# A change to a kernel

A Trainium2 kernel in raw Bass. Each change is traced through the code before it is run; then its result is given, and at the end why.

## The inputs

From the reference program:

~~~python
D_MODEL = 1024
BATCH = 1
SEQ = 512
DEPTH = 1
CHUNK = 64
D_MIX = D_MODEL
HEAD_DIM = 64
ATT_WIDTH = 3 * D_MIX // 8
ATT_HEADS = ATT_WIDTH // HEAD_DIM
ATT_PAST_CHUNKS = 8
ATT_BAND = (ATT_PAST_CHUNKS + 1) * CHUNK
REL_CLIP = 128
ML_WIDTH = 3 * D_MIX // 8
ML_HEADS = ML_WIDTH // HEAD_DIM
CONV_WIDTH = 4
GLA_WIDTH = D_MIX - ATT_WIDTH - ML_WIDTH
GLA_HEADS = 4
GLA_DV = GLA_WIDTH // GLA_HEADS
GLA_DK = GLA_DV // 2
GLA_KW = GLA_HEADS * GLA_DK
GLA_RANK = 16
GLA_TAU = 16.0
IN_SPLITS = (ATT_WIDTH, ATT_WIDTH, ATT_WIDTH, ATT_WIDTH,
             ML_WIDTH, ML_WIDTH, ML_WIDTH, ML_WIDTH, ML_HEADS, ML_HEADS, ML_WIDTH,
             GLA_KW, GLA_KW, GLA_WIDTH, GLA_RANK, GLA_WIDTH)
D_IN = sum(IN_SPLITS)
EPS = 1e-6
NEG = -1e30
MLA_HEADS = 8
QK_NOPE_DIM = 64
QK_ROPE_DIM = 32
QK_HEAD_DIM = QK_NOPE_DIM + QK_ROPE_DIM
V_HEAD_DIM = 64
Q_LORA_RANK = 256
KV_LORA_RANK = 128
ROPE_THETA = 10000.0
Q_BLOCK = 128
MLA_OUT = MLA_HEADS * V_HEAD_DIM
RWKV_HEADS = 8
def setup_inputs(seed=0):
    out = dict(first_inputs(seed))
    for name, value in second_inputs(seed + 1).items():
        if name != "x":
            out[name + "_2"] = value
    return out
def setup_inputs(seed=0):
    import zlib
    import numpy as np
    out = dict(_drawn_inputs(seed))
    spreads = {}
    factors = {'b_alpha': 2.772,
     'rel_bias': 7.004,
     'q_norm_g_2': 3.966,
     'kv_norm_g_2': 3.301,
     'mla_out_g_2': 4.472,
     'rwkv_w2_2': 8.0,
     'rwkv_a0_2': 4.002,
     'rwkv_a2_2': 4.034,
     'rwkv_k_k_2': 8.0,
     'rwkv_k_a_2': 5.991,
     'rwkv_gn_g_2': 6.605,
     'rwkv_gn_b_2': 7.302,
     'router_b_2': 3.964,
     'exp_b1_2': 8.0,
     'exp_b2_2': 6.427,
     'ln2_g_2': 2.809,
     'ln2_b_2': 2.863}
    for name, (base, spread) in spreads.items():
        noise = np.random.default_rng([zlib.crc32(name.encode()), seed]).standard_normal(out[name].shape)
        drawn = base * np.exp(spread * noise) if base else spread * noise
        out[name] = __import__('jax').numpy.asarray(drawn.astype(out[name].dtype))
    for name, factor in factors.items():
        out[name] = (out[name] * factor).astype(out[name].dtype)
    return out
~~~

## The kernel

This version passes the check below. Parts that the changes do not touch are left out, as marked.

~~~python
import math
from contextlib import ExitStack
import concourse.bass as bass
import concourse.mybir as mybir
import numpy as np
ALU = mybir.AluOpType
ACT = mybir.ActivationFunctionType
AX = mybir.AxisListType
F32 = mybir.dt.float32
BF16 = mybir.dt.bfloat16
F32R = mybir.dt.float32r
I32 = mybir.dt.int32
U32 = mybir.dt.uint32
P = 128
SEQ = 512
D = 1024
TT = SEQ // P
DT = D // P
NEG = -1e30
CHUNK = 64
HD = 64
AW = 384
AH = AW // HD
REL = 128
MW = 384
MH = MW // HD
# ... lines 27 to 35 left out
QL, KVL, ROPE, NOPE, VD = 256, 128, 32, 64, 64
QK = NOPE + ROPE
NH = 8
# ... lines 39 to 63 left out
        self.sem = nc.alloc_semaphore(name=name)
# ... lines 65 to 72 left out
        self.sem = nc.alloc_semaphore(name=name)
# ... lines 74 to 78 left out
class Core:
    def __init__(self, nc, ctx):
        self.nc = nc
        self.ctx = ctx
        self.banks = ctx.enter_context(nc.psum_tensor("banks", [P, NBANK, 512], F32))
# ... lines 84 to 89 left out
        self.ones = ctx.enter_context(nc.sbuf_tensor("ones", [P, P], F32))
# ... lines 91 to 133 left out
def projection(c, name, loads, units, beside=None, split=None, under_way=0):
# ... lines 135 to 147 left out
    def other(engine, who, at):
        for place, piece in (beside[who] if beside else ()):
            if place == at:
# ... lines 151 to 279 left out
def mixers(c, A, mod, b1_parts, unused_rows, y, vec, rows_in, ahead):
    nc = c.nc
    H = MH
    signals = []
    def own(name, step=1):
        signals.append(Signal(nc, "mix_" + name, step))
        return signals[-1]
    FEATURES, TOKENS = "features", "tokens"
    groups = [(FEATURES, ((3468, 256), (1536, 256))),
              (TOKENS, ((3724, 272), (3072, 12), (3996, 128))),
              (FEATURES, ((1792, 512),)),
              (TOKENS, ((2304, 384), (1152, 128))),
              (FEATURES, ((0, 512),)),
              (FEATURES, ((512, 256),)),
              (TOKENS, ((768, 384), (1280, 128))),
              (TOKENS, ((1408, 128), (2688, 384))),
              (TOKENS, ((3084, 384), (4124, 128)))]
    width = [sum(n for _, n in ranges) for _, ranges in groups]
    nbank = [TT if kind == TOKENS else w // P for (kind, _), w in zip(groups, width)]
    offset = [sum(nbank[:g]) for g in range(len(groups) + 1)]
    quarters = [(4 * g + q, g, q, b) for g in range(len(groups)) for q in range(4) for b in range(nbank[g])]
    first = [next(m for m, at in enumerate(quarters) if at[1] == g) for g in range(len(groups))]
# ... lines 302 to 307 stand in the diff
    NM = len(units)
    start = [sum((TT - i) * P for i in range(j)) for j in range(TT)]
    ml_step = {first[4] + 2 + (3 * i) // 2: i for i in range(NM + 4)}
    att_units = [(h, t) for h in range(AH) for t in range(TT)]
    NA = len(att_units)
    att_step = {first[7] + 1 + (5 * i) // 4: i for i in range(NA + 3)}
    conv_order = (0, 1, 3, 4, 2, 5)
    conv_at = [first[1] + 3, first[1] + 7, first[3] + 2, first[3] + 6, first[3] + 10, first[3] + 14]
    norms_at = first[7] + 4
    scale_at = {norms_at + 13 + t: t for t in range(TT)}
    gain_at = {norms_at + 17 + t: t for t in range(TT)}
    mo_at = {norms_at + 21 + t: t for t in range(TT)}
    gg_at, silu_early = norms_at + 25, {end - 2: (0, 1), end - 1: (2,)}
    half_pieces = [1, 3, 5, 7, 9, 11, 13, 15, 16, 17, 18, 19, 20, 22] + list(range(24, 34))
    half_at = {piece_at[n] + (1 if nbank[n // 4] == 2 else 2): i for i, n in enumerate(half_pieces)}
    gate_chain = range(gates_at + 9, gates_at + 15)
    part_at, at_m = {}, 0
    for m, i in sorted(half_at.items()):
        for kk in range(4):
            at_m = max(at_m + 1, m - 1 if i == 4 else m)
# ... lines 328 to 332 left out
    ml_pad_at = [next(m for m, i in ml_step.items() if i == max(TT * h - 2, 0)) for h in range(MH)]
# ... lines 334 to 356 left out
    g_turned, rank_ready, x_ready, logs_asked, logs_done = (own("gates_turned"), own("rank_copied"), own("alpha_ready"),
                                                            own("logs_asked"), own("logs_done"))
# ... lines 359 to 366 left out
    mo_ready, mo_taken = own("ml_out"), own("ml_out_taken")
# ... lines 368 to 372 left out
    ao_ready, ao_taken = own("att_out"), own("att_out_taken")
    gates_made, gated = own("gates_made"), own("gated")
    w_in, c_in, c_ready, summed = ([own(f"ada_{i}_in", 16) for i in range(2)], own("c_in", 16), own("silu_c"),
                                   own("ada_summed"))
    part_added = own("ada_part_added")
    row_in, row_done, row_stored = [own(f"ada_b_{i}_in", 16) for i in range(2)], own("mod_rows_done"), own("mod_stored", 16)
    with ExitStack() as ctx:
        def sb(name, shape, dt=F32):
            return ctx.enter_context(nc.sbuf_tensor(name, shape, dt))
# ... lines 382 to 385 left out
        ahead["place"] = nc.alloc_sbuf_tensor_at("enter_w_ahead", [P, len(ahead["landed"]), 2, 512], F32, offset=nc.sbuf_base)
        ahead["offset"] = nc.sbuf_base
        qk_m = sb("ml_qk", [P, 6, SEQ])
        v_m = sb("ml_v", [P, TT, MH, HD + 1])
        tok_a = sb("gla_tokens", [P, TT, 412])
        mo = sb("ml_gate", [P, TT, MW])
        room = Carve(sb("mixer_room", [P, 7680])[:])
        free_x = Carve(c.x[:].rearrange("p t d -> p (t d)"))
        v_a, tok_e, a_all = free_x(TT, AW), free_x(TT, 512), free_x(SEQ)
        a_row = a_all[0:H, :]
        qk_g, la, F, t1, t2 = room(2, SEQ), room(SEQ), room(SEQ), room(SEQ), room(SEQ)
        qm, ktok, at, st, rank = room(TT, GH, P), room(TT, P), room(2, SEQ), room(2, GW), room(SEQ)[0:RANK, :]
        room.at = 0
        qk_a, s_a, pT, bias, k_pad = room(6, SEQ), room(3, SEQ), room(2, SEQ), room(2, SEQ), room(2, SEQ)
        b1_room = ExitStack()
        b1 = b1_room.enter_context(nc.sbuf_tensor("expert_b", [P, 2 * FF // 4], F32))[:]
        b1_three = b1_room.enter_context(nc.sbuf_tensor("expert_b_parts", [P, 3, 2 * FF // 4], BF16))
        b1_room.close()
        ml_room = Carve(sb("ml_room", [P, 3072])[:])
        gi, gf, mt1, mt2, lf, m_row = (ml_room(SEQ)[0:H, :] for _ in range(6))
        ml_room.at = 0
        sd = ml_room(2, start[-1] + P)
        ml_room.at = 0
        ml_square, gla_square = ml_room(TT, MH, HD), ml_room(TT, GH, GDV)
        ml_room.at = 0
# ... lines 411 to 418 stand in the diff
        taps, bias_if = sb("conv_taps", [P, CONV, 6]), sb("bias_if", [H, 2])
        wa, ba = sb("w_alpha_s", [RANK, GKW]), sb("b_alpha_s", [P, 1])
        g_col, stat = sb("norm_col", [P, DT]), sb("mix_stat", [P, 2, TT])
        diff, into, outof, carry = (sb(name, [P, TT]) for name in ("gla_diff", "gla_into", "gla_outof", "gla_carry"))
        top, total, rinv = sb("att_top", [P, NA]), sb("att_total", [P, NA]), sb("att_rinv", [P, NA])
        w_m = vec[:, 0:4, :].rearrange("p r d -> p (r d)").rearrange("p (h k n) -> p h k n", h=2, k=4)
        acc, c_col = vec[:, 4, :].rearrange("p (q n) -> p q n", q=2), sb("c_col", [P, DT])
        xk = A["x"].rearrange("a (t p) d -> p (a t) d", p=P)
        w_src = A["w_in"].rearrange("a (k p) n -> p (a k) n", p=P)
        ada = A["ada_w_2"].rearrange("a (k p) n -> p (a k) n", p=P)
        mod_rows = mod.rearrange("(a n) -> a n", a=1)
        y_ml, y_gla = y[:, :, AW:AW + MW], y[:, :, AW + MW:D]
        by_head = lambda v, heads: v.rearrange("p t (h d) -> p t h d", h=heads)
        gv, q_g, k_g = tok_a[:, :, 0:GW], qk_g[:, 0, :], qk_g[:, 1, :]
        MID, CLAMP = P // 2 - 1, 40.0 * TAU
        by_tile = lambda v: v.rearrange("p (t s) -> p t s", t=TT)
        half_of = lambda h: slice((h % 2) * HD, (h % 2 + 1) * HD)
        rows = lambda h: slice(h * GDK, (h + 1) * GDK)
        tile = lambda t: slice(t * P, (t + 1) * P)
        with nc.Block("mixers") as block:
            @block.sync
            def _(sp):
# ... lines 441 to 474 left out
                        sp.wait_ge(go_ready.sem, TT)
                        load_bias(0)
                        load_bias(1)
                    if n in (32, 33, 35):
                        load_bias({32: 2, 33: 3, 35: 4}[n])
                load_bias(5)
                sp.wait_ge(mo_ready.sem, MH)
                for n, landed_ahead in enumerate(ahead["landed"]):
                    sp.dma_start(ahead["place"][:, n], ahead["sources"][n]).then_inc(landed_ahead.sem, 16)
            @block.gpsimd
            def _(pool):
                nc.gpsimd.memset(c.ident[:], 0.0)
                c.pool(pool, nc.gpsimd.memset(c.ones[:], 1.0))
                nc.gpsimd.affine_select(out=c.ident[:], in_=c.ident[:], compare_op=ALU.not_equal, fill=1.0,
                                        base=0, pattern=[[-1, P]], channel_multiplier=1).then_inc(ident_ready.sem, 1)
                def load_half(i):
                    q, half = divmod(i, 2)
                    if i >= 2:
                        pool.wait_ge(part_added.sem, 4 * (i - 1))
# ... lines 494 to 508 stand in the diff
                                        base=0, pattern=[[1, P]], channel_multiplier=-1)
                nc.gpsimd.affine_select(out=c.upper_strict[:], in_=c.upper_strict[:], compare_op=ALU.is_gt, fill=0.0,
                                        base=0, pattern=[[1, P]], channel_multiplier=-1)
                nc.gpsimd.affine_select(out=bound[:, 0:P], in_=bound[:, 0:P], compare_op=ALU.is_ge, fill=NEG,
                                        base=0, pattern=[[1, P]], channel_multiplier=-1).then_inc(filled.sem, 1)
                def mask_corner(h):
                    pool.wait_ge(bias_in[h % 2].sem, 16 * (h // 2 + 1))
                    nc.gpsimd.memset(bias[0:CHUNK, h % 2, SEQ - CHUNK:SEQ], NEG).then_inc(bias_ready.sem, 1)
                pool.wait_ge(x_in[TT - 1].sem, 16)
                load_half(0)
                load_row(0)
                load_row(1)
                for i in range(1, len(half_pieces)):
                    load_half(i)
                    if i >= 21:
                        mask_corner(i - 19)
                    if i % 2 == 0 and i >= 4:
                        store_row(i // 2 - 2)
                        load_row(i // 2)
# ... lines 528 to 536 left out
            def _(pe):
                taken = [None]
                def idle(out, n):
                    for _ in range(n):
                        nc.tensor.matmul(out, hn[:, 0, 0, 0:P], hn[:, 0, 0, 0:out.shape[-1]], start=True, stop=True)
                def own_last_bank(signal, n):
                    if taken[0] is not None:
                        pe.wait_ge(*taken[0])
                    taken[0] = (signal.sem, n)
# ... lines 546 to 556 left out
                            pe.wait_ge(evacuated.sem, offset[before[-1]] + b + 1)
                    for kk in range(2):
                        k = 2 * q + kk
                        for p, r in ((0, 1), (0, 0), (1, 0)):
                            w = parts[:, n % PLACES, p if kind == FEATURES else r, kk, :]
                            if kind == FEATURES:
                                left, right, out = w[:, b * P:(b + 1) * P], hn[:, r, k, :], c.banks[:, b, :]
                            else:
                                left, right, out = hn[:, p, k, tile(b)], w[:, 0:width[g]], c.banks[:, b, 0:width[g]]
                            last = nc.tensor.matmul(out, left, right, start=(k == 0 and r == 1), stop=(k == DT - 1 and p == 1))
                    if q == 3:
                        last.then_inc(products.sem, 1)
                    elif b == nbank[g] - 1:
                        last.then_inc(used.sem, 1)
                def turn_gates():
                    pe.wait_ge(evacuated.sem, offset[2])
                    for bank, at, n in ((4, GW, RANK), (5, GW + RANK, H), (6, GW + RANK + H, H)):
                        for t in range(TT):
                            last = nc.tensor.transpose(c.banks[0:n, bank, tile(t)], tok_a[:, t, at:at + n], c.ident[:])
                    last.then_inc(g_turned.sem, 1)
# ... lines 577 to 582 stand in the diff
                    pe.wait_ge(rows_ready.sem, 1)
                    idle(c.banks[:, 6, :], 11)
                    pe.wait_ge(exps_done.sem, 1)
                    for bank, x in ((5, mt2), (6, mt1)):
                        for t in range(TT):
                            last = nc.tensor.transpose(c.banks[:, bank, t * H:(t + 1) * H], x[:, tile(t)], c.ident[0:H, 0:H])
                    last.then_inc(cols_turned.sem, 1)
                def turn_keys():
                    idle(c.banks[:, 4, :], 4)
                    pe.wait_ge(scaled.sem, 1)
                    for t in range(TT):
                        last = nc.tensor.transpose(c.banks[:, 4, tile(t)], k_g[:, tile(t)], c.ident[:])
                    last.then_inc(k_turned.sem, 1)
# ... lines 596 to 602 stand in the diff
                    nc.tensor.matmul(c.banks[:, 4 + t % 2, :], k_g[:, tile(t)], qm[:, t].rearrange("p h s -> p (h s)"),
                                     start=True, stop=True).then_inc(gs_ready.sem, 1)
                    if t < TT - 1:
                        if t >= 1:
                            pe.wait_ge(state_ready.sem, t)
                        nc.tensor.matmul(c.banks[:, 6, 0:GW], ktok[:, t, :], gv[:, t, :], start=True, stop=True).then_inc(kv_ready.sem, 1)
                def gla_out(t):
                    pe.wait_ge(gs_masked.sem, t + 1)
                    if t >= 1:
                        pe.wait_ge(state_ready.sem, t)
                    own_last_bank(go_taken, t + 1)
                    for h in range(GH):
                        o = c.banks[:, 7, h * GDV:(h + 1) * GDV]
                        if t >= 1:
                            nc.tensor.matmul(o, qm[:, t, h, :], st[:, (t - 1) % 2, h * GDV:(h + 1) * GDV], start=True, stop=False)
                        last = nc.tensor.matmul(o, at[:, t % 2, tile(h)], gv[:, t, h * GDV:(h + 1) * GDV], start=(t == 0), stop=True)
                    last.then_inc(go_ready.sem, 1)
                def ml_scores(i):
                    h, j = units[i]
                    if i == 0:
# ... lines 623 to 633 left out
                def ml_out(h):
                    pe.wait_ge(evacuated.sem, offset[4])
                    pe.wait_ge(sd_ready.sem, TT * (h + 1))
                    own_last_bank(mo_taken, h + 1)
                    for t in range(TT):
                        for j in range(t + 1):
                            a = start[j] + (t - j) * P
                            last = nc.tensor.matmul(c.banks[:, 7, t * (HD + 1):(t + 1) * (HD + 1)], sd[:, h % 2, a:a + P],
                                                    v_m[:, j, h, :], start=(j == 0), stop=(j == t))
                    last.then_inc(mo_ready.sem, 1)
                def att_scores(i):
                    h, t = att_units[i]
                    if i == 0:
                        pe.wait_ge(evacuated.sem, offset[6])
                        pe.wait_ge(sd_ready.sem, NM)
                    if i >= 2:
                        pe.wait_ge(as_max.sem, i - 1)
                    pe.wait_ge(k_padded.sem, MH + h + 1)
                    nc.tensor.matmul(c.banks[:, 4 + i % 2, 0:(t + 1) * P], qk_a[:, h // 2, tile(t)],
                                     k_pad[:, h % 2, 0:(t + 1) * P], start=True, stop=True).then_inc(as_ready.sem, 1)
                def att_turn(i):
                    t = att_units[i][1]
                    if i >= 1:
                        pe.wait_ge(at_copied.sem, i)
                    idle(c.banks[:, 6, :], {0: 8, 11: 4}.get(i, 0))
                    pe.wait_ge(probs.sem, i + 1)
                    for b in range(t + 1):
                        last = nc.tensor.transpose(c.banks[:, 6, tile(b)], s_a[:, i % 3, tile(b)], c.ident[:])
# ... lines 662 to 680 stand in the diff
                        pe.wait_ge(normed.sem, t + 1)
                    else:
                        pe.wait_ge(last_normed.sem, 1)
                    for f in range(DT):
                        last = nc.tensor.transpose(c.banks[:, f, tile(t)], y[:, t, tile(f)], c.ident[:])
                        if t == TT - 1:
                            last.then_inc(turned_in.sem, 1)
                for m in range(stop_at):
                    if m < end:
                        quarter(*quarters[m])
                    if m == gates_at:
                        turn_gates()
                    if m == gates_at + 2:
                        alpha()
                    if m == cols_at:
                        pe.wait_ge(filled.sem, 1)
                        turn_cols()
                    if m == cols_at + 5:
                        turn_keys()
# ... lines 700 to 722 left out
                idle(c.banks[:, 4, :], 4)
            @block.scalar
            def _(act):
# ... lines 726 to 741 left out
                def evacuate(g, b):
# ... lines 743 to 750 left out
                    elif g == 3:
                        act.wait_ge(filled.sem, 1)
                        copied(v_m[:, b, :, 0:HD], bank[:, 0:MW].rearrange("p (h d) -> p h d", d=HD))
                        last = copied(y[:, b, 0:P], bank[:, MW:512], 0.5)
                    elif g == 4:
# ... lines 756 to 758 left out
                        last = copied(qk_a[:, b, :], bank, HD ** -0.5 if b < 3 else 1.0)
                    elif g == 5:
                        last = copied(qk_a[:, 4 + b, :], bank)
                    elif g == 6:
                        copied(v_a[:, b, :], bank[:, 0:AW])
# ... lines 764 to 771 left out
                def logs():
                    act.wait_ge(logs_asked.sem, 1)
                    nc.scalar.activation(mt2, mt1, ACT.Exp, scale=-1.0)
                    act.wait_ge(logs_asked.sem, 2)
# ... lines 776 to 793 left out
                def ml_take(h):
                    act.wait_ge(mo_ready.sem, h + 1)
                    o = c.banks[:, 7, 0:TT * (HD + 1)].rearrange("p (t d) -> p t d", t=TT)
                    copied(y_ml[:, :, h * HD:(h + 1) * HD], o[:, :, 0:HD])
                    copied(den[:, :, h], o[:, :, HD]).then_inc(mo_taken.sem, 1)
                def att_exp(i):
                    t = att_units[i][1]
                    act.wait_ge(as_max.sem, i + 1)
                    place = s_a[:, i % 3, 0:(t + 1) * P]
                    nc.scalar.activation(place, place, ACT.Exp, bias=top[:, i:i + 1], scale=-1.0,
                                         accum_out=total[:, i:i + 1]).then_inc(probs.sem, 1)
                def att_copy(i):
# ... lines 806 to 809 left out
                    copied(pT[:, i % 2, 0:(t + 1) * P], c.banks[:, 6, 0:(t + 1) * P]).then_inc(at_copied.sem, 1)
# ... lines 811 to 885 left out
            def _(dve):
# ... lines 887 to 895 left out
                    for i in range(3):
                        last = v.tensor_copy(b1_three[:, i, :], b1)
                        if i < 2:
                            c.dve(dve, last)
                            c.dve(dve, v.tensor_tensor(b1, b1, b1_three[:, i, :], ALU.subtract))
                    last.then_inc(b1_ready.sem, 1)
                def add_part(i, kk):
                    q, half = divmod(i, 2)
                    k, w, a = 4 * half + kk, w_m[:, half, kk, :], acc[:, q % 2, :]
                    if kk == 0:
                        dve.wait_ge(c_ready.sem, 1)
                        dve.wait_ge(w_in[half].sem, 16 * (q + 1))
                    if k == 0:
                        if q >= 2:
                            dve.wait_ge(summed.sem, q - 1)
                        last = v.tensor_scalar(a, w, c_col[:, k:k + 1], None, ALU.mult)
                    else:
                        dve.wait_ge(part_added.sem, 4 * i + kk)
                        last = v.scalar_tensor_tensor(out=a, in0=w, scalar=c_col[:, k:k + 1], in1=a, op0=ALU.mult, op1=ALU.add)
                    last.then_inc(part_added.sem, 1)
# ... lines 916 to 922 stand in the diff
                    dve.wait_ge(evacuated.sem, 3 + f if f < 2 else offset[2] + f - 1)
                    if i >= 2:
                        dve.wait_ge(conv_done.sem, i - 1)
                    c.dve(dve, v.tensor_scalar(o, x, taps[:, CONV - 1, f:f + 1], None, ALU.mult))
                    for back in range(1, CONV):
                        last = v.scalar_tensor_tensor(out=o[:, back:SEQ], in0=x[:, 0:SEQ - back],
                                                      scalar=taps[:, CONV - 1 - back, f:f + 1], in1=o[:, back:SEQ],
                                                      op0=ALU.mult, op1=ALU.add)
                        if back < CONV - 1:
                            c.dve(dve, last)
                    last.then_inc(conv_ready.sem, 1)
                def gate_rows():
                    dve.wait_ge(c.bias_stored.sem, 16)
                    dve.wait_ge(g_turned.sem, 1)
                    v.tensor_scalar(gi, c.banks[0:H, 5, :], bias_if[:, 0:1], None, ALU.add)
                    c.dve(dve, v.tensor_scalar(gf, c.banks[0:H, 6, :], bias_if[:, 1:2], None, ALU.add))
                def ask_gate_logs():
                    v.scalar_tensor_tensor(out=mt1, in0=gf, scalar=-1.0, in1=gf, op0=ALU.mult, op1=ALU.max)
                    v.tensor_scalar(lf, gf, 0.0, None, ALU.min).then_inc(logs_asked.sem, 1)
                def ask_alpha_logs():
# ... lines 943 to 945 left out
                    v.tensor_scalar(la, F, 0.0, None, ALU.min).then_inc(logs_asked.sem, 1)
                def take_logs():
                    dve.wait_ge(logs_asked.sem, 2)
# ... lines 949 to 951 left out
                def alpha_sums():
                    for t in range(TT):
                        last = v.tensor_tensor_scan(F[:, tile(t)], c.ones[:], la[:, tile(t)], 0.0, ALU.mult, ALU.add)
                    c.dve(dve, last)
                def gate_sums():
                    c.dve(dve, v.tensor_tensor_scan(gf, c.ones[0:H, 0:1].broadcast_to([H, SEQ]), lf, 0.0, ALU.mult, ALU.add))
# ... lines 958 to 1001 left out
                def zero_pads():
                    dve.wait_ge(go_ready.sem, TT)
                    dve.wait_ge(state_ready.sem, TT - 1)
                    v.memset(k_pad[HD:P, 0, :], 0.0)
                    c.dve(dve, v.memset(k_pad[0:HD, 1, :], 0.0))
# ... lines 1007 to 1011 left out
                def pad_att_keys(h):
                    dve.wait_ge(evacuated.sem, offset[6])
                    if h < 2:
                        dve.wait_ge(ms_ready.sem, TT * (MH - 2 + h + 1))
# ... lines 1016 to 1028 left out
                def decayed(i):
# ... lines 1030 to 1032 left out
                    if h >= 2 and j == 0:
                        dve.wait_ge(mo_ready.sem, h - 1)
                    v.scalar_tensor_tensor(out=sd[:, h % 2, start[j]:start[j] + SEQ - j * P], in0=c.banks[:, 5 + i % 2, j * P:SEQ],
                                           scalar=HD ** -0.5, in1=dec[:, i % 2, j * P:SEQ], op0=ALU.mult,
                                           op1=ALU.mult).then_inc(sd_ready.sem, 1)
                def att_mask(i):
                    h, t = att_units[i]
                    w = (t + 1) * P
                    if t == 0:
                        dve.wait_ge(bias_ready.sem, h + 1)
                    dve.wait_ge(as_ready.sem, i + 1)
                    if i >= 3:
                        dve.wait_ge(at_turned.sem, i - 2)
                    v.tensor_tensor_reduce(out=s_a[:, i % 3, 0:w], in0=c.banks[:, 4 + i % 2, 0:w], in1=bias[:, h % 2, SEQ - w:SEQ],
                                           scale=-1.0, scalar=3.0e38, op0=ALU.add, op1=ALU.min,
                                           accum_out=top[:, i:i + 1]).then_inc(as_max.sem, 1)
                def att_finish(i):
                    h, t = att_units[i]
                    dve.wait_ge(probs.sem, i + 1)
                    c.dve(dve, v.reciprocal(rinv[:, i:i + 1], total[:, i:i + 1]))
# ... lines 1053 to 1059 stand in the diff
                    pair = slice(2 * (step % 2), 2 * (step % 2) + 2)
                    if step == 0:
                        dve.wait_ge(mo_taken.sem, H)
                    if step < 2:
                        v.tensor_tensor(ml_square[:, pair], ml[:, pair], ml[:, pair], ALU.mult).then_inc(squared.sem, 1)
                    elif step < 4:
                        dve.wait_ge(squared.sem, step - 1)
                        v.tensor_reduce(ml_s[:, pair], ml_square[:, pair], AX.X, ALU.add)
                    elif step < 6:
                        v.tensor_tensor(gla_square[:, pair], gla[:, pair], gla[:, pair], ALU.mult).then_inc(squared.sem, 1)
                        if step == 5:
                            c.dve(dve, v.scalar_tensor_tensor(out=den[:], in0=den[:], scalar=-1.0, in1=den[:], op0=ALU.mult, op1=ALU.max))
                    elif step == 6:
                        dve.wait_ge(squared.sem, 3)
                        v.tensor_reduce(gla_s[:, pair], gla_square[:, pair], AX.X, ALU.add)
                        c.dve(dve, v.tensor_tensor(den[:], den[:], em_col[:], ALU.max))
                    elif step == 7:
                        dve.wait_ge(squared.sem, 4)
                        c.dve(dve, v.tensor_reduce(gla_s[:, pair], gla_square[:, pair], AX.X, ALU.add))
                        v.tensor_scalar(gla_s[:], gla_s[:], 1.0 / GDV, RMS_EPS, ALU.mult, ALU.add)
                        c.dve(dve, v.tensor_tensor(den[:], den[:], den[:], ALU.mult))
                    elif step == 8:
                        c.dve(dve, v.tensor_scalar(den[:], den[:], RMS_EPS, None, ALU.mult))
                        v.scalar_tensor_tensor(out=ml_s[:], in0=ml_s[:], scalar=1.0 / HD, in1=den[:], op0=ALU.mult,
# ... lines 1084 to 1088 left out
                def scale_tile(t):
                    ml, gla = by_head(y_ml, MH), by_head(y_gla, GH)
                    dve.wait_ge(inverse_done.sem, 1)
                    v.tensor_tensor(ml[:, t], ml[:, t], ml_s[:, t, :].unsqueeze(2).broadcast_to([P, MH, HD]), ALU.mult)
# ... lines 1093 to 1103 left out
                def open_gates(place, tanh):
                    return v.scalar_tensor_tensor(out=place, in0=tanh, scalar=1.0, in1=place, op0=ALU.add, op1=ALU.mult)
# ... lines 1106 to 1138 left out
                for m in range(stop_at):
# ... lines 1140 to 1177 left out
                    for h in range(1, MH):
# ... lines 1179 to 1233 left out
def joined(c, name, h, vec, before, after, done_with):
# ... lines 1235 to 1262 left out
    with ExitStack() as ctx:
        def sb(what, shape, dt=F32):
            return ctx.enter_context(nc.sbuf_tensor(name + "_" + what, shape, dt))
        if entering:
# ... lines 1267 to 1273 left out
            landing = lambda n: ahead["place"][:, n] if n < early else rest[:, n - early] if n < OUT else latent_landing[:, n - OUT]
# ... lines 1275 to 1283 left out
        with nc.Block(name) as block:
# ... lines 1285 to 1293 left out
            def _(sp):
# ... lines 1295 to 1303 left out
                if entering:
                    ahead_of = after["under_way"]
                    sp.wait_ge(products.sem, 2 * TT)
                    for n in range(4):
                        sp.dma_start(ahead_of["place"](n), ahead_of["piece"](n)).then_inc(ahead_of["landed"][n].sem, 16)
# ... lines 1309 to 1320 left out
            def _(pe):
# ... lines 1322 to 1350 left out
                def idle(bank, n):
                    for _ in range(n):
                        nc.tensor.matmul(c.banks[:, bank, :], yT[:, 0, 0, 0:P], yT[:, 0, 0, :], start=True, stop=True)
                def latents(t):
                    if t == 0:
                        idle(6, 7)
# ... lines 1357 to 1381 left out
                if entering:
# ... lines 1383 to 1387 left out
                    idle(4, 12)
# ... lines 1389 to 1452 left out
            def _(dve):
# ... lines 1454 to 1503 left out
                def centred(dst, t, cols, row):
                    return v.scalar_tensor_tensor(out=dst[:, t, cols], in0=wide[:, t, cols], scalar=mv[:, t, 0:1],
                                                  in1=row[:, cols], op0=ALU.subtract, op1=ALU.mult)
                def scaled(dst, src, t, cols, row):
                    return v.scalar_tensor_tensor(out=dst[:, t, cols], in0=src[:, t, cols], scalar=s_col[:, t:t + 1],
                                                  in1=row[:, cols], op0=ALU.mult, op1=ALU.add)
# ... lines 1510 to 1542 left out
def hybrid_then_moe(nc, A, out):
    with ExitStack() as ctx:
# ... lines 1545 to 1548 left out
        mod = nc.dram_tensor("mod_scratch", [6 * D], F32).ap()
# ... lines 1550 to 1555 left out
        with ExitStack() as entry:
            vec = entry.enter_context(nc.sbuf_tensor("enter_rows", [P, 5, D], F32))
# ... lines 1558 to 1581 left out
        room = c.far.enter_context(nc.sbuf_tensor("rwkv_room", [P, 6 * RSLOT], F32, side="right"))
# ... lines 1583 to 1588 left out
        vec = ctx.enter_context(nc.sbuf_tensor("final_vectors", [P, 3, D], F32))
# ... lines 1590 to 1606 left out
def second_pieces(nc, w_in, free):
# ... lines 1608 to 1611 left out
    def place(n):
# ... lines 1613 to 1617 left out
    return dict(piece=piece, place=place, offset=free + SECOND_LANDING,
                landed=[Signal(nc, f"second_weights_{i}_in", 16) for i in range(4)])
def second_projection(c, A, hT, lat, raw, qT, kT, v_tok, flat, small, later, under_way, done_with):
# ... lines 1621 to 1663 left out
    with ExitStack() as ctx:
        def sb(what, shape, dt=F32):
            return ctx.enter_context(nc.sbuf_tensor("second_" + what, shape, dt))
        assert nc.sbuf_base == under_way["offset"], (nc.sbuf_base, under_way["offset"])
        sb("landing_room", [P, RAWS, 2, 512])
        landing = under_way["place"]
# ... lines 1670 to 1686 left out
        with nc.Block("second_projection") as block:
# ... lines 1688 to 1697 left out
            def _(pool):
# ... lines 1699 to 1706 left out
                for place, source in later:
                    pool.dma_start(place, source, **slow).then_inc(c.loaded.sem, 16)
# ... lines 1709 to 1987 left out
def rwkv_small(nc, ctx):
    def sb(name, shape):
        return ctx.enter_context(nc.sbuf_tensor(name, shape, F32))
# ... lines 1991 to 2014 left out
def attend_and_prepare(c, raw, qT, kT, v_tok, mix, small, kept, done_with):
# ... lines 2016 to 2050 left out
    with ExitStack() as ctx:
        def sb(name, shape, **at):
            return ctx.enter_context(nc.sbuf_tensor(name, shape, F32, **at))
        room = Carve(sb("prepare_room", [P, 4 * RP * SEQ], side="right")[:])
        a, F, kk, e = (room(RP, SEQ) for _ in range(4))
        s, pT = sb("attention_scores", [P, 3, SEQ]), sb("attention_pT", [P, 2, SEQ])
        top, total, rinv = (sb("attention_" + x, [P, n]) for x in ("top", "total", "rinv"))
        mask = sb("causal_bias", [P, SEQ])
        with nc.Block("attend_and_prepare") as block:
# ... lines 2060 to 2088 left out
            def _(pe):
# ... lines 2090 to 2103 left out
                def out(i):
# ... lines 2105 to 2109 left out
                    for b in range(t + 1):
                        last = nc.tensor.matmul(c.banks[:, 4 + g % 2, h * VD:(h + 1) * VD], pT[:, i % 2, tile(b)],
# ... lines 2112 to 2161 left out
            def _(act):
                def copy(i):
# ... lines 2164 to 2167 left out
                    nc.scalar.activation(pT[:, i % 2, 0:w], c.banks[:, 2 + i % 2, 0:w], ACT.Copy).then_inc(copied_p.sem, 1)
# ... lines 2169 to 2199 left out
            def _(dve):
# ... lines 2201 to 2211 left out
                def take(g):
# ... lines 2213 to 2215 left out
                    c.dve(dve, v.reciprocal(rinv[:, of_tile], total[:, of_tile]))
                    dve.wait_ge(out_ready.sem, (g + 1) * NH)
                    place = mix[:, t, 0:NH * VD]
                    last = v.tensor_tensor(place.rearrange("p (h d) -> p h d", h=NH),
                                           c.banks[:, 4 + g % 2, :].rearrange("p (h d) -> p h d", h=NH),
                                           rinv[:, of_tile].unsqueeze(2).broadcast_to([P, NH, VD]), ALU.mult)
# ... lines 2222 to 2224 left out
                    v.tensor_tensor_reduce(out=c.banks[:, 4 + g % 2, :], in0=place, in1=place, scale=1.0, scalar=0.0, op0=ALU.mult,
                                           op1=ALU.add, accum_out=stat[:, 0, t:t + 1]).then_inc(taken.sem, 1)
                def cumulate(f):
                    dve.wait_ge(decays_in.sem, f + 1)
                    for t in range(TT):
                        last = v.tensor_tensor_scan(F[:, f, tile(t)], c.ones[:], e[:, f, tile(t)], 0.0, ALU.mult, ALU.add)
# ... lines 2231 to 2303 left out
def rwkv_core(c, ar, bT, kT, vT, inverse, v_tok, b_tok, k_tok, into, outof, bd, o_part, m0v, free, work, gate, latent, ahead, row_parts):
# ... lines 2305 to 2320 left out
    B, S = 4, 32
# ... lines 2322 to 2351 left out
    with ExitStack() as ctx:
        NB = ctx.enter_context(nc.sbuf_tensor("block_rows", [P, S, S], F32))
        XTB = ctx.enter_context(nc.sbuf_tensor("block_inverse_T", [P, S, S], F32))
# ... lines 2355 to 2361 left out
        s_head, r_head = ctx.enter_context(nc.sbuf_tensor("head_sums", [P, TT, RH], F32)), ctx.enter_context(
            nc.sbuf_tensor("head_roots", [P, TT, RH], F32))
        y = NB[:].rearrange("p a b -> p (a b)").rearrange("p (r h s) -> p r h s", r=2, h=4)
        u = XTB[:].rearrange("p a b -> p (a b)").rearrange("p (r n) -> p r n", r=2)
        with nc.Block("rwkv_core") as block:
            @block.sync
            def _(sp):
                for i, row in enumerate(gate["gains"]):
                    sp.dma_start(gains[i], row).then_inc(gains_in.sem, 16)
# ... lines 2371 to 2393 left out
            def _(pool):
# ... lines 2395 to 2428 left out
                for t in range(TT):
                    place, root = latent["rows"](t), latent["roots"][:, t:t + 1].broadcast_to([P, NH * VD])
                    c.pool(pool, nc.gpsimd.tensor_tensor(place, place, root, ALU.mult))
                    nc.gpsimd.tensor_tensor(place, place, latent["gains"], ALU.mult).then_inc(latents_scaled.sem, 1)
# ... lines 2433 to 2692 left out
            def _(dve):
# ... lines 2694 to 2718 left out
                for i in range(S - 1):
                    n, m = i + 1, S - 1 - i
                    product = tmp[:, 0:n * m].rearrange("p (a b) -> p a b", a=n)
                    place = XTB[:, 0:n, i + 1:S]
                    c.dve(dve, nc.vector.tensor_tensor(product, NB[:, i, i + 1:S].unsqueeze(1).broadcast_to([P, n, m]),
                                                       XTB[:, 0:n, i].unsqueeze(2).broadcast_to([P, n, m]), ALU.mult))
                    last = nc.vector.tensor_tensor(place, place, product, ALU.add)
# ... lines 2726 to 2749 left out
                def gate_rows(t, k=None):
                    heads, cols = part_of(k)
                    dve.wait_ge(roots.sem, t + 1 + (k or 0))
                    own_rows, place, root = m0v[:, t, cols], o_part[:, t, cols], r_head[:, t, heads]
# ... lines 2754 to 2757 left out
                    c.dve(dve, nc.vector.tensor_tensor(place, own_rows, scale_row[:, t, cols], ALU.mult))
                    nc.vector.tensor_tensor(place, place, shift_row[:, t, cols], ALU.add).then_inc(gated.sem, 1)
# ... lines 2760 to 2813 left out
def mixed(c, A, h, h_rows, sums, part, leave_rows, final, bias2, rb, ahead, done_with):
    nc = c.nc
    with ExitStack() as ctx:
        hT = ctx.enter_context(nc.sbuf_tensor("hT2", [P, DT, SEQ], F32))
        rw = ctx.enter_context(nc.sbuf_tensor("router_w", [P, DT, E], F32))
        vec = ctx.enter_context(nc.sbuf_tensor("leave_rows", [P, 5, D], F32))
# ... lines 2820 to 2832 left out
def load_expert_chunk(c, A, engine, e, ch, place=None):
# ... lines 2834 to 2839 left out
    engine.dma_start(c.raw[:, ch % RAW if place is None else place, :].rearrange("p (k n) -> p k n", k=2),
                     src.rearrange("o p k n -> p (o k) n")).then_inc(c.landed[ch].sem, 16)
def experts(c, A, h, h_rows, bias_rows, sums, gates, slots, plan, vec, out, gates_T, bias2, rb, done_with):
    nc = c.nc
    HALF = FF // 2
    with ExitStack() as ctx:
        def sb(name, shape, dt=F32):
            return ctx.enter_context(nc.sbuf_tensor(name, shape, dt))
# ... lines 2848 to 2854 left out
        ones = sb("ones_bf", [P, P], BF16)
# ... lines 2856 to 2920 left out
        with nc.Block("experts") as block:
            @block.sync
            def _(sp):
                def expert(place):
                    return sp.value_load(plan[0:1, bass.ds(place, 1)], min_val=0, max_val=E - 1)
# ... lines 2926 to 2983 left out
            def _(pool):
# ... lines 2985 to 2991 left out
                nc.gpsimd.memset(ones[:], 1.0).then_inc(c.pool_ready.sem, 1)
# ... lines 2993 to 3028 left out
            def _(pe):
# ... lines 3030 to 3033 left out
                def bias():
                    for g in range(4):
                        rows = slice(32 * g, 32 * g + 3)
                        last = nc.tensor.matmul(c.banks[:, g, :], ones[rows, :], b1row[rows, :], start=True, stop=False)
# ... lines 3038 to 3081 left out
                def count_members():
# ... lines 3083 to 3086 left out
                    for b in range(1, TT + 1):
                        last = nc.tensor.matmul(c.banks[:, 1, b * E:(TT + 1) * E], c.ones[:], rows[:, 0:(TT + 1 - b) * E],
# ... lines 3089 to 3148 left out
            def _(dve):
                v = nc.vector
                def low(ch, s, place=None):
                    dve.wait_ge(hi_ready.sem, 1 + s)
                    nc.vector.tensor_tensor(w_lo[:, ch % SPLIT, :], c.raw[:, ch % RAW if place is None else place, :], w_hi[:, ch % SPLIT, :],
# ... lines 3154 to 3225 left out
                def place():
# ... lines 3227 to 3231 left out
                    c.dve(dve, v.tensor_tensor_scan(cum[:], c.ones[:, 0:E], extra[:, 0, :], 0.0, ALU.mult, ALU.add))
# ... lines 3233 to 3272 left out
                place()
# ... lines 3274 to 3357 left out
            def _(act):
                def high(ch, s, landed, later, place=None):
# ... lines 3360 to 3362 left out
                    nc.scalar.activation(w_hi[:, ch % SPLIT, :], c.raw[:, ch % RAW if place is None else place, :], ACT.Copy).then_inc(hi_ready.sem, 1)
# ... lines 3364 to 3440 left out
_INS = ["x", "norm_g", "w_in", "b_gates", "conv_w", "w_alpha", "b_alpha", "ml_norm_g", "gla_norm_g", "w_out",
        "final_g", "c_2", "positions_2", "emb_ln_g_2", "emb_ln_b_2", "ada_w_2", "ada_b_2", "w_in_2", "q_norm_g_2",
# ... lines 3443 to 3455 left out
    A = {name: nc.dram_tensor(f"in_{name}", a.shape, mybir.dt.from_np(a.dtype), kind="ExternalInput").ap()
         for name, a in arrays.items()}
# ... lines 3458 to 3461 left out
~~~

## The check

Each version is built for the chip and then run in the instruction-level simulator with its race detector on. The run must end, and the outputs must be finite and agree with the reference within bounds. A version can fail by a data race, a semaphore race, a deadlock, NaN or inf, wrong values, a read of memory that it has not written, or a refusal by the build. The simulator fills memory that was never written with NaN and refuses most reads of bytes that still belong to an earlier tile.

## Change 1, to the kernel above

~~~diff
--- before.py
+++ after.py
@@ -302,6 +302,7 @@
     piece_at = [next(m for m, at in enumerate(quarters) if at[0] == n) for n in range(4 * len(groups))]
     pieces, end = 4 * len(groups), len(quarters)
     RAWS, PLACES, ROW = 2, 3, 32
+    SUM_AT = 512 - P
     gates_at, cols_at = first[2], first[3] + 2
     tile_at = [cols_at + 6 + 2 * t for t in range(TT)]
     units = [(h, j) for h in range(H) for j in range(TT)]
@@ -411,8 +412,7 @@
         tanh_late, tanh_gla = ml_room(TT, P), ml_room(TT, P)
         dec = sb("decay", [P, 2, SEQ])
         tanh_early = dec[:].rearrange("p a (t n) -> p (a t) n", n=2 * P)
-        row_at_32 = sb("mod_rows", [ROW + 1, 2 * 512])
-        row = row_at_32[ROW:ROW + 1, :].rearrange("k (q n) -> k q n", q=2)
+        row = sb("mod_rows", [P, 2, P])
         bound = sb("exponent_bound", [P, SEQ])
         b_col, em_col, den, ml_s = (sb(name, [P, TT, H]) for name in ("b_cols", "em_cols", "ml_den", "ml_stat"))
         ml_g, gla_g, gla_s = sb("ml_norm", [P, MW]), sb("gla_norm", [P, GW]), sb("gla_stat", [P, TT, GH])
@@ -494,15 +494,18 @@
                     pool.dma_start(w_m[:, half, :, :],
                                    ada[:, 4 * half:4 * half + 4, q * 512:(q + 1) * 512]).then_inc(w_in[half].sem, 16)
                 def load_row(q):
-                    pool.dma_start(row[:, q % 2, :], A["ada_b_2"][:, q * 512:(q + 1) * 512]).then_inc(row_in[q % 2].sem, 16)
+                    pool.dma_start(row[::ROW, q % 2, :], A["ada_b_2"][:, q * 512:(q + 1) * 512].rearrange(
+                        "a (g n) -> (a g) n", n=P)).then_inc(row_in[q % 2].sem, 16)
                 def store_row(q):
                     pool.wait_ge(row_done.sem, q + 1)
-                    pool.dma_start(mod_rows[:, q * 512:(q + 1) * 512], row[:, q % 2, :]).then_inc(row_stored.sem, 16)
+                    pool.dma_start(mod_rows[:, q * 512:(q + 1) * 512].rearrange("a (g n) -> (a g) n", n=P),
+                                   row[::ROW, q % 2, :]).then_inc(row_stored.sem, 16)
                     pool.wait_ge(row_stored.sem, 16 * (q + 1))
                 for m in (c.upper, c.upper_strict):
                     nc.gpsimd.memset(m[:], 1.0)
                 nc.gpsimd.memset(c.zeros[:], 0.0)
                 nc.gpsimd.memset(qm, 0.0)
+                nc.gpsimd.memset(row[:], 0.0)
                 nc.gpsimd.memset(v_m[:, :, :, HD:HD + 1], 1.0)
                 c.pool(pool, nc.gpsimd.memset(bound[:], 0.0))
                 nc.gpsimd.affine_select(out=c.upper[:], in_=c.upper[:], compare_op=ALU.is_ge, fill=0.0,
@@ -577,6 +580,7 @@
                 def alpha():
                     pe.wait_ge(small_in.sem, 16 * 6)
                     pe.wait_ge(rank_ready.sem, 1)
+                    pe.wait_ge(row_done.sem, 1)
                     own_last_bank(logs_asked, 2)
                     nc.tensor.matmul(c.banks[:, 7, :], wa[:], rank, start=True, stop=True).then_inc(x_ready.sem, 1)
                 def turn_cols():
@@ -596,7 +600,7 @@
                 def gla_scores(t):
                     if t == 0:
                         pe.wait_ge(*taken[0])
-                        idle(c.banks[:, 7, :], 7)
+                        idle(c.banks[:, 7, 0:SUM_AT], 7)
                     pe.wait_ge(k_copied.sem, 1)
                     if t >= 2:
                         pe.wait_ge(gs_masked.sem, t - 1)
@@ -662,19 +666,28 @@
                     last.then_inc(at_turned.sem, 1)
                 def att_out(i):
                     h, t = att_units[i]
-                    own_last_bank(ao_taken, i + 1)
+                    if i < 2:
+                        pe.wait_ge(mo_taken.sem, MH)
+                    else:
+                        pe.wait_ge(ao_taken.sem, i - 1)
                     if i == 11:
-                        idle(c.banks[:, 7, :], 4)
+                        idle(c.banks[:, 7, 2 * HD:SUM_AT], 4)
                     pe.wait_ge(at_copied.sem, i + 1)
                     pe.wait_ge(evacuated.sem, offset[7])
                     for b in range(t + 1):
-                        last = nc.tensor.matmul(c.banks[:, 7, 0:HD], pT[:, i % 2, tile(b)], v_a[:, b, h * HD:(h + 1) * HD],
+                        last = nc.tensor.matmul(c.banks[:, 7, i % 2 * HD:(i % 2 + 1) * HD], pT[:, i % 2, tile(b)], v_a[:, b, h * HD:(h + 1) * HD],
                                                 start=(b == 0), stop=(b == t))
                     last.then_inc(ao_ready.sem, 1)
                 def add_partitions(q):
-                    own_last_bank(row_done, q + 1)
+                    if q == 1:
+                        pe.wait_ge(logs_asked.sem, 2)
+                    if q >= 1:
+                        pe.wait_ge(row_done.sem, q)
                     pe.wait_ge(part_added.sem, 4 * (2 * q + 2))
-                    nc.tensor.matmul(c.banks[:, 7, :], c.ones[:], acc[:, q % 2, :], start=True, stop=True).then_inc(summed.sem, 1)
+                    for g in range(P // ROW):
+                        last = nc.tensor.matmul(c.banks[g * ROW:(g + 1) * ROW, 7, SUM_AT:], c.ones[:, 0:ROW],
+                                                acc[:, q % 2, g * P:(g + 1) * P], start=True, stop=True)
+                    last.then_inc(summed.sem, 1)
                 pe.wait_ge(ident_ready.sem, 1)
                 for t in range(TT):
                     if t < TT - 1:
@@ -916,7 +929,7 @@
                 def add_bias(q):
                     dve.wait_ge(summed.sem, q + 1)
                     dve.wait_ge(row_in[q % 2].sem, 16 * (q // 2 + 1))
-                    v.tensor_tensor(row[:, q % 2, :], c.banks[ROW:ROW + 1, 7, :], row[:, q % 2, :], ALU.add).then_inc(row_done.sem, 1)
+                    v.tensor_tensor(row[:, q % 2, :], c.banks[:, 7, SUM_AT:], row[:, q % 2, :], ALU.add).then_inc(row_done.sem, 1)
                 def conv(i):
                     f = conv_order[i]
                     x, o = qk_m[:, f, :], dec[:, i % 2, :]
@@ -1053,7 +1066,7 @@
                     dve.wait_ge(gates_opened.sem, 1 if h < 4 else 2)
                     dve.wait_ge(ao_ready.sem, i + 1)
                     place = y[:, t, h * HD:(h + 1) * HD]
-                    v.scalar_tensor_tensor(out=place, in0=c.banks[:, 7, 0:HD], scalar=rinv[:, i:i + 1], in1=place,
+                    v.scalar_tensor_tensor(out=place, in0=c.banks[:, 7, i % 2 * HD:(i % 2 + 1) * HD], scalar=rinv[:, i:i + 1], in1=place,
                                            op0=ALU.mult, op1=ALU.mult).then_inc(ao_taken.sem, 1)
                 def norms(step):
                     ml, gla = by_head(y_ml, MH), by_head(y_gla, GH)
~~~

### Trace

1. The diff, hunk by hunk.
 - `SUM_AT = 512 - P` = 384, a column of PSUM bank 7.
 - `row` changes from partition 32 of a [33, 1024] tensor to [P, 2, P]: 4096 bytes per partition become 1024.
 - `load_row` and `store_row` use `row[::ROW, ...]` (partitions 0, 32, 64, 96). A Pool memset of `row` is added.
 - `alpha` gains a wait on `row_done` 1.
 - The idle in `gla_scores` narrows to columns 0:384 of bank 7.
 - `att_out` leaves `own_last_bank`. It alternates columns 0:64 and 64:128, and its idle covers 128:384.
 - `add_partitions` leaves `own_last_bank`. It runs four 32-column matmuls into 384:512, one per quadrant.
 - `add_bias` reads `c.banks[:, 7, SUM_AT:]` over 128 partitions.
 - `att_finish` reads the alternating half.

2. Layout: does the smaller `row` move later tensors under `expert_b`, whose space was released earlier? `bias` in `experts` multiplies `b1row[rows, :]` into a 512-wide bank, which suggests `2 * FF // 4` = 512. Then `b1` takes 2048 bytes and `b1_three` 3072, 5120 in total. `ml_room` alone, allocated directly over them, is 12288 bytes. The overlay stays inside `ml_room`, and the total shrinks by 3072 bytes. This closes.

3. First writers of `row`: `add_bias` now reads all 128 partitions, while the DMA fills only four. `nc.gpsimd.memset(row[:], 0.0)` writes the rest. `c.pool(pool, nc.gpsimd.memset(bound[:], 0.0))` follows it on Pool before `load_row(0)`. Each core reaches `bound` only after its share of `row`, so that completion covers the memset. DVE then waits on `row_in`, which comes later still. No unwritten byte is read.

4. DMA indexing: `ada_b_2` q*512..q*512+511 becomes four rows of 128, placed on partitions 0, 32, 64, 96. The step of 32 rows is in the leading dimension, and the Trainium skill's DMA warning concerns non-leading dimensions. `store_row` writes the same four rows back in the same order. Values for q=0, q=5 and q=11 map alike.

5. Are the matmuls legal? `c.ones[:, 0:ROW]` is [128, 32] and the right operand is [128, 128]. Outputs start at partitions 0, 32, 64, 96, the allowed column tiles. Each `start=True` clears its own quadrant after earlier PE groups have finished issuing, and no accumulation group stays open across it. All 128 partitions of 384:512 are written before `summed` rises. `add_bias` has one PSUM input. Sums are right.

6. Deadlock: does `alpha` wait for a sum issued after it? Groups 0 to 3 have 16 quarters each, so `gates_at` = 32 and `alpha` is at m=34. `half_at` puts half 0 at m=6 and half 1 at 14, whose parts run at 14..17. Halves 2 and 3 are at 22 and 30, parts to 33. So sum 0 can be issued from about 18, well ahead of `alpha`. Sum 1 needs the part at 33, and it waits for `logs_asked` 2, which requires `alpha`. The lines placing `add_partitions` are left out, but these numbers allow sum 0 before and sum 1 after. The former ownership chain imposed the same `logs_asked` wait if that order holds. No cycle shows.

7. Byte ownership in bank 7. `gla_out` uses 0:256 (GW = 256). `ml_out` uses 0:260. Attention uses 0:128 and the idles end at 384. Sums own 384:512 once `alpha`, the only full-width user, is done. `alpha` waits for `row_done` 1, and sum 1 waits for `logs_asked` 2. Later sums wait for `row_done` q. Byte for byte there is no overlap.

8. Attention halves: `att_out(0)` and `att_out(1)` wait for `mo_taken` 6. `att_out(2)` waits for `ao_taken` 1, the finish of unit 0 in the same half. Unit 11 waits for 10, and unit 23 waits for 22. So each reused half has been read. But `att_out(1)` is not held by `ao_taken` 1.

9. Question: may PE write bank 7 while DVE reads other columns of it? `att_out(1)` writes columns 64:128 on partitions 0..127 after `mo_taken` 6, `at_copied` 2 and `evacuated`. DVE's `att_finish(0)` reads columns 0:64 after `ao_ready` 1, then increments `ao_taken`. Nothing makes PE wait for that increment: `at_copied` comes from ACT, and its chain through `probs` 2 and `as_max` 2 does not require the first `ao_taken`, so far as the printed waits show. For unit 11 the wait is `ao_taken` 10, which leaves `att_finish(10)` free to read 0:64 while the idle writes 128:384 and the product writes 64:128.

10. The same for the sums. `add_bias(q)` reads 384:512 after `summed` q+1. A following `ml_out` waits on `taken[0]`, which no longer holds `row_done`, so PE may write bank 7 during that read. Conversely, `add_partitions(q)` waits only for `row_done` q and `part_added`, so it can write while ACT in `ml_take` or DVE in `att_finish` reads bank 7. Formerly `own_last_bank` imposed the previous reader's completion before each of these users.

11. Does column separation excuse this? The Trainium skill's PSUM page says no: TensorE writing one bank and quadrant while VectorE or ScalarE reads it is a collision, disjoint columns included, and the chip does not arbitrate. All these accesses cover all four quadrants. So the removed waits leave bank accesses unordered, a bank conflict even though the bytes are apart. Whether the detector compares banks or only bytes does not appear in the printed lines.

12. Weighing: layout, initialisation, sums, DMA mapping and the semaphore counts hold up. The outstanding exposure is bank 7, shared by PE writes and DVE or ACT reads with no wait between them, repeated for most attention units. The forecast is a bank conflict reported as a data race. The main doubt is that bytes never overlap, in which case a byte-wise detector would let it pass.

Verdict before the run: it fails with a data race (chance of passing: 44 in 100).

### Result

The version failed with a data race.

~~~text
PsumBankConflict: PSUM bank conflict (core 0): PE WRITE(banks) and the earlier Activation READ(banks) both use PSUM bank 7, partitions 0-31, and nothing orders them: the earlier instruction is Activation instruction #77 and engine PE is only synchronized with Activation instructions through #76.
Prior Instruction I-2089 : ACT Activation wait:S[mix_gla_out]>=4 out=[dt.float32@h_mix_set+3840:[[4096, 128], [1, 256]]] in=[dt.float32@banks_set+3584:[[4096, 128], [1, 256]], 0, 1, 0] func=ActivationFunctionType.Copy  update:S[mix_gla_out_taken]++1
Current Instruction I-940 :  PE Matmult wait:S[mix_ada_part_added]>=32 out=[dt.float32@banks_set+3968:[[4096, 32], [1, 128]]] in=[dt.float32@enter_rows_set+4608:[[5120, 128], [1, 128]], dt.float32@ones_set:[[128, 128], [1, 32]]] start_tensor_calc=True stop_tensor_calc=True tile_size=(128, 32) tile_position=(0, 0) 
~~~

## Trying a fix

Step 10 found this. `part_added` 32 makes the PE write `add_partitions(3)`, columns 384:512; Activation #77 reads columns 0:256 after `mix_gla_out` 4. Without `own_last_bank`, PE knows Activation only through #76. Step 9's `att_out` has the same slip, so both need the ownership wait back.

~~~diff
--- before.py
+++ after.py
@@ -667,8 +667,5 @@
                 def att_out(i):
                     h, t = att_units[i]
-                    if i < 2:
-                        pe.wait_ge(mo_taken.sem, MH)
-                    else:
-                        pe.wait_ge(ao_taken.sem, i - 1)
+                    own_last_bank(ao_taken, i + 1)
                     if i == 11:
                         idle(c.banks[:, 7, 2 * HD:SUM_AT], 4)
@@ -680,8 +677,5 @@
                     last.then_inc(ao_ready.sem, 1)
                 def add_partitions(q):
-                    if q == 1:
-                        pe.wait_ge(logs_asked.sem, 2)
-                    if q >= 1:
-                        pe.wait_ge(row_done.sem, q)
+                    own_last_bank(row_done, q + 1)
                     pe.wait_ge(part_added.sem, 4 * (2 * q + 2))
                     for g in range(P // ROW):
~~~

Every printed user of bank 7 again waits for the previous reader and records its own, which also guards `gla_out`, `ml_out` and the idles. The four quadrant sums, the smaller `row` and the alternating attention columns stay. The waits restored are those of the passing version in the same issue order, so a deadlock is unlikely; `alpha`'s extra wait was already met in the failing run. A value fault in the new row layout could still show, but its indexing holds. Chance of passing: 93 in 100.

The patched version passed the check.

The pass confirms that the two restored waits order bank 7 for the checker; the patched version was not run on a chip. This cures the fault. It gives up `att_out(i)` running beside `att_finish(i - 1)`, so the alternating halves no longer serve an overlap. Neither hunk was tested alone. "Every printed user of bank 7" records its own is false: the idle in `gla_scores` only waits, and the opening transposes do neither.

## Why change 1 failed

The rule is the one in the Trainium skill's PSUM page: two engines may not use one bank and quadrant unordered, even at disjoint columns. Before the change, `own_last_bank` made each caller wait for the reader that the previous caller had recorded in `taken[0]`. A chip would be harmed where the two overlap in time: the page measures `PSUM_COLLISION`, status 1004, and mostly wrong read data. This kernel on a chip: not run.

The trace in hindsight. Step 10 decided it, in "`add_partitions(q)` waits only for `row_done` q and `part_added`". It named `ml_take` and `att_finish` as readers; the reported one is the Activation copy after `gla_out(3)`, whose lines are left out. Step 11 supplied the rule. Step 7 is too narrow in calling `alpha` the only full-width user: the opening transposes also fill all of bank 7, 128 columns at a time, before the loop.

The failing run settles the doubt of steps 11 and 12: the checker compares bank and partitions, since columns 384:512 and 0:256 share no byte.

Step 9's pair, `att_out(1)` against `att_finish(0)`, was not reported. The order of the DVE loop is left out, so the try's statement that `att_out` has the same slip is an inference from the printed waits. The patched version lacks it: each `att_out` waits on `taken[0]`, which after an earlier unit holds that unit's `ao_taken`, or the `row_done` of a sum that itself waited down the same chain. Step 2 inferred 512 for `2 * FF // 4`; steps 6 and 9 rested partly on left-out lines.

To carry over. When a change splits one PSUM bank by columns and drops the wait for the bank's previous reader, check every TensorE write against each read or write of that bank and quadrant by ScalarE or VectorE, and the accesses of those two engines against each other, whatever the columns.
